# A change to a kernel

A Trainium2 kernel in Tile for eight cores. Each change is traced through the code before it is run; then its result is given, and at the end why.

## The inputs

From the reference program:

~~~python
D_MODEL = 2048
BATCH = 1
SEQ = 512
DEPTH = 1
CHUNK = 64
D_MIX = D_MODEL
D_CONV = D_MIX // 2
CONV_GROUPS = 8
CONV_WIDTH = 3
D_GLA_V = D_MIX - D_CONV
GLA_HEADS = 4
GLA_DV = D_GLA_V // GLA_HEADS
GLA_DK = GLA_DV // 2
D_GLA_K = GLA_HEADS * GLA_DK
GATE_RANK = 16
GATE_NORMALIZER = 16.0
D_FF = 4 * D_MODEL
EPS = 1e-6
IN_SIZES = (D_CONV, D_CONV, D_CONV, D_GLA_K, D_GLA_K, D_GLA_V, D_GLA_V, GATE_RANK)
D_IN = sum(IN_SIZES)
kernel_name = "hymba_conv_gla_sqrelu_block"
_drawn_inputs = setup_float32
def setup_float32(seed: int = 0) -> dict:
    key = jax.random.key(0)
    ks = jax.random.split(key, 14)
    f32 = jnp.float32
    nrm = lambda k, shape, s: jax.random.normal(k, shape, f32) * s
    gain = lambda k, shape: 1.0 + 0.02 * jax.random.normal(k, shape, f32)
    return {
        "x": jax.random.normal(ks[0], (BATCH, SEQ, D_MODEL), f32),
        "norm1_g": gain(ks[1], (DEPTH, D_MODEL)),
        "w_in": nrm(ks[2], (DEPTH, D_MODEL, D_IN), D_MODEL ** -0.5),
        "w_gate_up": nrm(ks[3], (DEPTH, GATE_RANK, D_GLA_K), GATE_RANK ** -0.5),
        "b_gate": nrm(ks[4], (DEPTH, D_GLA_K), 0.1),
        "conv_w": nrm(ks[5], (DEPTH, D_CONV, CONV_WIDTH), CONV_WIDTH ** -0.5),
        "conv_norm_g": gain(ks[6], (DEPTH, D_CONV)),
        "gla_norm_g": gain(ks[7], (DEPTH, GLA_DV)),
        "w_out": nrm(ks[8], (DEPTH, D_MIX, D_MODEL), D_MIX ** -0.5),
        "norm2_g": gain(ks[9], (DEPTH, D_MODEL)),
        "w_ff1": nrm(ks[10], (DEPTH, D_MODEL, D_FF), D_MODEL ** -0.5),
        "w_ff2": nrm(ks[11], (DEPTH, D_FF, D_MODEL), D_FF ** -0.5),
        "norm_f_g": gain(ks[12], (D_MODEL,)),
    }
def setup_float32(seed=0):
    import zlib
    import numpy as np
    out = dict(_drawn_inputs(seed))
    spreads = {}
    factors = {'b_gate': 3.608,
     'conv_norm_g': 4.672,
     'gla_norm_g': 7.89,
     'norm2_g': 3.511,
     'norm_f_g': 2.913}
    for name, (base, spread) in spreads.items():
        noise = np.random.default_rng([zlib.crc32(name.encode()), seed]).standard_normal(out[name].shape)
        drawn = base * np.exp(spread * noise) if base else spread * noise
        out[name] = __import__('jax').numpy.asarray(drawn.astype(out[name].dtype))
    for name, factor in factors.items():
        out[name] = (out[name] * factor).astype(out[name].dtype)
    return out
def setup_inputs():
    return {k: jnp.asarray(v).astype(jnp.bfloat16) for k, v in setup_float32(0).items()}
~~~

## The kernel

This version passes the check below.

~~~python
import math
from concourse import mybir
import concourse.bass as bass
C8 = ("core_a", "core_b", "hbm")
C4 = ("core_b", "hbm")
BF = mybir.dt.bfloat16
F32 = mybir.dt.float32
ACT = mybir.ActivationFunctionType
OP = mybir.AluOpType
EPS = 1e-6
def input_shard_spec():
    return {
        "w_gate_up": (None, None, C4),
        "b_gate": (None, C4),
        "conv_w": (None, C4, None),
        "conv_norm_g": (None, C4),
        "w_out": (None, None, C8),
        "norm2_g": (None, C8),
        "w_ff1": (None, None, C8),
        "w_ff2": (None, None, C8),
        "norm_f_g": (C8,),
    }
def kernel(tc, ins, outs):
    nc = tc.nc
    out = outs[0]
    groups = [list(range(8))]
    x = ins["x"][0]
    w_in = ins["w_in"][0].rearrange("(k p) n -> p k n", p=128)
    pid = nc.sync.partition_id()
    pid_v = nc.vector.partition_id()
    with tc.sbuf_pool(name="sb", bufs=1) as sb, tc.sbuf_pool(name="wk", bufs=2) as wk, tc.tile_pool(
        name="ps", bufs=1, space=bass.MemoryType.PSUM
    ) as pp:
        def bank(tag, bufs, dt=F32, n=512):
            return pp.tile([128, n], dt, name=tag, tag=tag, bufs=bufs)
        nc.scalar.preload_act_table_set("natural_log_exp_and_others")
        def share(tag, shape, name, dt=BF):
            return sb.tile(shape, dt, name=name, tag=tag)
        xs2 = [share(f"x_{i}", [128, 2, 2048], f"x{i}") for i in range(2)]
        xs = [xs2[i // 2][:, i % 2, :] for i in range(4)]
        w_qk = share("w2_0", [128, 2, 16, 128], "w_qk")
        w_v = share("w2_1", [128, 16, 256], "w_v")
        w_og = share("w2_2", [128, 16, 256], "w_og")
        w_a = sb.tile([128, 16, 32], BF, name="w_a")
        vec = sb.tile([22, 128], BF, name="vec")
        cw_b = sb.tile([128, 2, 3], BF, name="cw_b")
        wg = sb.tile([128, 128], BF, name="wg")
        bg = sb.tile([1, 128], BF, name="bg")
        gf_b = sb.tile([128, 256], BF, name="gf_b")
        x_own = sb.tile([128, 4, 256], BF, name="x_own")
        w_o = sb.tile([128, 16, 256], BF, name="w_o")
        w1 = [share(f"w1_{i}", [128, 16, 256], f"w1_{i}") for i in range(4)]
        w2 = []
        def ldx(i):
            nc.sync.dma_start(out=xs[i], in_=x[i * 128 : (i + 1) * 128, :])
        def ldw(dst, off, n):
            for s in (0, 8):
                nc.sync.dma_start(out=dst[:, s : s + 8, :], in_=w_in[:, s : s + 8, bass.ds(off, n)])
        hi = pid // 4
        nc.gpsimd.memset(w_a[:], 0.0)
        nc.gpsimd.memset(wg[:], 0.0)
        ldx(0)
        ldx(1)
        nc.sync.dma_start(out=vec[0:16, :], in_=ins["norm1_g"][0].rearrange("(k p) -> k p", p=128))
        nc.sync.dma_start(out=vec[16:18, :], in_=ins["norm2_g"][0].rearrange("(k p) -> k p", p=128))
        nc.sync.dma_start(out=vec[18:20, :], in_=ins["conv_norm_g"][0].rearrange("(k p) -> k p", p=128))
        nc.sync.dma_start(out=vec[20:22, :], in_=ins["gla_norm_g"][0].rearrange("(k p) -> k p", p=128))
        ldw(w_v, 4096 - hi * 3072 + (pid % 4) * 256, 256)
        ldw(w_qk[:, 1], 3584 - hi * 1408 + (pid % 4) * (hi * 128 + 128), 128)
        nc.sync.dma_start(out=w_a[:, :, 0:16], in_=w_in[:, :, 6144:6160])
        ldx(2)
        ldx(3)
        for j in range(4):
            nc.sync.dma_start(out=wg[32 * j : 32 * j + 16, :], in_=ins["w_gate_up"][0])
        nc.sync.dma_start(out=bg[:], in_=ins["b_gate"][:, :])
        nc.sync.dma_start(out=cw_b[:], in_=ins["conv_w"][0].rearrange("(m p) k -> p m k", p=128))
        ldw(w_qk[:, 0], 3072 - hi * 1024 + (pid % 4) * (hi * 128 + 128), 128)
        ldw(w_og, 5120 - hi * 5120 + (pid % 4) * 256, 256)
        wo_v = ins["w_out"][0].rearrange("(k p) n -> p k n", p=128)
        bulk = []
        def ldb(out, in_):
            d = nc.sync.dma_start(out=out, in_=in_)
            if len(bulk) >= 2:
                after(d, bulk[-2])
            bulk.append(d)
            return d
        def after(d, e):
            tc.add_manual_dep(
                d.ins,
                e.ins.name,
                mybir.DependencyInfo(mybir.DependencyClass.Sync, mybir.DependencyReason.DATA),
                reason="pace",
            )
        def ldb4(dst, src):
            for s in range(0, 16, 4):
                ldb(dst[:, s : s + 4, :], src[:, s : s + 4, :])
        ldb4(w_o, wo_v)
        xo_v = x.rearrange("(a p) n -> p a n", p=128)
        for t in (0, 2):
            ldb(x_own[:, t : t + 2, :], xo_v[:, t : t + 2, bass.ds(pid * 256, 256)])
        w1_v = ins["w_ff1"][0].rearrange("(k p) n -> p k n", p=128)
        for i in range(4):
            ldb4(w1[i], w1_v[:, :, i * 256 : (i + 1) * 256])
        nc.sync.dma_start(out=gf_b[:], in_=ins["norm_f_g"][:].unsqueeze(0).broadcast_to([128, 256]))
        w2_v = ins["w_ff2"][0].rearrange("(r f j p) n -> f j p r n", r=8, f=4, j=2)
        def load_w2(gate):
            for f in range(4):
                w2.append(share(f"w2_{f}", [128, 2, 8, 256], f"w2_{f}"))
                for j in range(2):
                    d = ldb(w2[f][:, j], w2_v[f, j])
                    if f + j == 0:
                        after(d, gate)
        identz = sb.tile([128, 384], BF, name="identz")
        ident = identz[:, 128:256]
        ones_m = sb.tile([128, 128], BF, name="ones_m")
        tri = sb.tile([128, 128], F32, name="tri")
        blk = sb.tile([128, 2], F32, name="blk")
        epst = sb.tile([128, 1], F32, name="epst")
        U = sb.tile([128, 2, 514], F32, name="U")
        lns = sb.tile([128, 1], F32, name="lns")
        ones_b = sb.tile([1, 128], BF, name="ones_b")
        g = nc.gpsimd
        def fill_where_zero(t, pattern, base, cm, fill, n):
            g.affine_select(
                out=t, in_=t, pattern=pattern, base=base, channel_multiplier=cm, compare_op=OP.not_equal, fill=fill
            )
        g.memset(identz[:], 0.0)
        fill_where_zero(ident[:], [[-1, 128]], 0, 1, 1.0, 128)
        g.memset(epst[:], EPS)
        g.memset(ones_m[:], 1.0 / 128)
        g.memset(tri[:], 1.0 / 16)
        g.affine_select(
            out=tri[:], in_=tri[:], pattern=[[-1, 128]], base=0, channel_multiplier=1, compare_op=OP.is_gt, fill=0.0
        )
        g.memset(tri[64:128, 0:64], 0.0)
        g.memset(blk[:], 0.0)
        g.memset(blk[0:64, 0:1], 1.0 / 16)
        g.memset(blk[64:128, 1:2], 1.0 / 16)
        g.memset(U[:, :, 0:2], 0.0)
        g.memset(lns[:], -0.5 * math.log(128.0))
        g.memset(ones_b[:], 1.0)
        cols = sb.tile([128, 22], F32, name="cols")
        cw = sb.tile([128, 2, 3], F32, name="cw")
        wz = sb.tile([128, 256], BF, name="wz")
        nc.vector.memset(wz[:], 0.0)
        wps = bank("sm", 4)
        for _ in range(22):
            nc.tensor.matmul(wps[:, 0:256], wz[:, 0:128], wz[:], start=True, stop=True)
        wout = sb.tile([128, 1], F32, name="wout")
        nc.vector.tensor_copy(out=wout[:], in_=wps[:, 0:1])
        vps = bank("sm", 4, BF, 1024)
        nc.tensor.transpose(vps[:, 0:22], vec[:, :], ident[0:22, 0:22])
        nc.vector.tensor_copy(out=cols[:], in_=vps[:, 0:22])
        g1c = cols[:, 0:16]
        def rs(dst, src, scale, bias=0.0):
            n = src.shape[0]
            nc.scalar.activation(dst, src, ACT.Ln, bias=epst[0:n, :], scale=scale)
            nc.scalar.activation(dst, dst, ACT.Exp, scale=-0.5, bias=bias)
        uT = [share(f"uT_{h}", [128, 16, 256], f"uT{h}") for h in range(2)]
        def stats(i):
            junk = wk.tile([128, 2048], BF, name="junk", tag="junk", bufs=2)
            ss = wk.tile([128, 1], F32, name="ss")
            sb_ = wk.tile([128, 1], F32, name="ssb")
            nc.scalar.activation(junk[:, 0:1088], xs[i][:, 0:1088], ACT.Square, accum_out=ss[:])
            nc.vector.scalar_tensor_tensor(
                out=junk[:, 1088:],
                in0=xs[i][:, 1088:],
                scalar=1.0,
                in1=xs[i][:, 1088:],
                op0=OP.mult,
                op1=OP.mult,
                accum_out=sb_[:],
            )
            nc.vector.tensor_tensor(out=ss[:], in0=ss[:], in1=sb_[:], op=OP.add)
            r = wk.tile([128, 1], F32, name="rstd")
            rs(r[:], ss[:], 1.0 / 2048)
            dg = wk.tile([128, 128], BF, name="diag", bufs=4)
            nc.vector.tensor_scalar(out=dg[:], in0=ident[:], scalar1=r[:], scalar2=None, op0=OP.mult)
            return dg
        def transp(i, dg, tags, act):
            h, t = i // 2, i % 2
            for kq in range(4):
                ps = bank(tags[kq % len(tags)], 4)
                for j in range(4):
                    k = 4 * kq + j
                    nc.tensor.matmul(
                        ps[:, j * 128 : j * 128 + 128], xs[i][:, k * 128 : (k + 1) * 128], dg[:], start=True, stop=True
                    )
                dst = uT[h][:, 4 * kq : 4 * kq + 4, t * 128 : t * 128 + 128]
                if kq in act:
                    for j in range(4):
                        k = 4 * kq + j
                        nc.scalar.activation(
                            dst[:, j, :], ps[:, j * 128 : j * 128 + 128], ACT.Identity, scale=g1c[:, k : k + 1]
                        )
                else:
                    nc.vector.tensor_tensor(
                        out=dst,
                        in0=ps[:].rearrange("p (j t) -> p j t", j=4),
                        in1=g1c[:, 4 * kq : 4 * kq + 4].unsqueeze(2).broadcast_to([128, 4, 128]),
                        op=OP.mult,
                    )
        def colblock(h, w, mid=None):
            ps = bank("mm", 4)[:, 0:256]
            for k in range(16):
                if k == 8 and mid:
                    mid()
                nc.tensor.matmul(ps, w[:, k, :], uT[h][:, k, :], start=k == 0, stop=k == 15)
            return ps
        def t256(name):
            return wk.tile([128, 256], F32, name=name, tag="t256", bufs=12)
        def t512(name):
            return wk.tile([128, 2, 256], F32, name=name, tag="t512", bufs=2)
        def two(ap):
            return ap.rearrange("p (m t) -> p m t", m=2)
        wv2 = [w_v[:, :, 0:128], w_v[:, :, 128:256]]
        wo2 = [w_og[:, :, 0:128], w_og[:, :, 128:256]]
        qk_s = [sb.tile([128, 2, 256], BF, name=f"qk_s{h}") for h in range(2)]
        v_s = [sb.tile([128, 2, 256], BF, name=f"v_s{h}") for h in range(2)]
        ys = [sb.tile([128, 2, 512], BF, name=f"ys{h}") for h in range(2)]
        S = share("S_X1", [128, 8, 256], "S", F32)
        Sb = {}
        hi_v = pid_v // 4
        def do_v(h, m, mid=None):
            ps = colblock(h, wv2[m], mid)
            nc.scalar.copy(v_s[h][:, m, :], ps)
        def do_qk(h, m, mid=None):
            ps = colblock(h, w_qk[:, m], mid)
            if m == 0:
                nc.scalar.copy(qk_s[h][:, m, :], ps)
            else:
                nc.vector.tensor_copy(out=qk_s[h][:, m, :], in_=ps)
        st = [{}, {}]
        def gla_a(h):
            aps = bank("sm", 4)[:, 0:256]
            for j in range(4):
                for k in range(4):
                    nc.tensor.matmul(
                        aps[32 * j : 32 * j + 32, :], w_a[:, 4 * j + k, :], uT[h][:, 4 * j + k, :], start=k == 0, stop=k == 3
                    )
            aT = wk.tile([128, 256], BF, name="aT")
            nc.vector.tensor_copy(out=aT[:], in_=aps)
            st[h]["aT"] = aT
        def gla_g(h):
            aT = st[h]["aT"]
            G = bank("sm", 4)[:, 0:256]
            for t in range(2):
                gt = G[:, t * 128 : t * 128 + 128]
                nc.tensor.matmul(gt, aT[:, t * 128 : t * 128 + 128], wg[:], start=True, stop=False)
                nc.tensor.matmul(gt, ones_b[:], bg[:], start=False, stop=True)
            la = t256("la")
            tmp = t256("tmp")
            nc.scalar.activation(tmp[:], G, ACT.Abs)
            nc.scalar.activation(tmp[:], tmp[:], ACT.Exp, scale=-1.0)
            nc.scalar.activation(tmp[:], tmp[:], ACT.Ln, bias=1.0)
            nc.vector.scalar_tensor_tensor(out=la[:], in0=G, scalar=0.0, in1=tmp[:], op0=OP.min, op1=OP.subtract)
            st[h]["la"] = la
        def gla_t(h):
            tp = bank("sm", 4, BF, 1024)
            for t in range(2):
                sl = slice(t * 128, t * 128 + 128)
                nc.tensor.transpose(tp[:, 384 * t : 384 * t + 128], qk_s[h][:, 1, sl], ident)
                for m in range(2):
                    nc.tensor.transpose(
                        tp[:, 384 * t + 128 * (m + 1) : 384 * t + 128 * (m + 2)], v_s[h][:, m, sl], ident
                    )
            tp3 = tp[:, 0:768].rearrange("p (t c) -> p t c", t=2)
            vt = wk.tile([128, 2, 256], BF, name="vt")
            nc.scalar.copy(vt[:], tp3[:, :, 128:384])
            st[h].update(vt=vt, tp3=tp3)
        def gla_d(h):
            la, tp3 = st[h]["la"], st[h]["tp3"]
            D = bank("sm", 4)
            nc.tensor.matmul(D[:, 0:256], tri[:], la[:], start=True, stop=True)
            for t in range(2):
                nc.tensor.matmul(
                    D[:, 256 + 2 * t : 258 + 2 * t], la[:, t * 128 : t * 128 + 128], blk[:], start=True, stop=True
                )
            ex = wk.tile([128, 260], F32, name="ex")
            nc.scalar.activation(ex[:], D[:, 0:260], ACT.Exp)
            kd = wk.tile([128, 2, 128], BF, name="kd")
            nc.vector.tensor_tensor(
                out=kd[:], in0=tp3[:, :, 0:128], in1=ex[:, 0:256].rearrange("p (t c) -> p t c", t=2), op=OP.mult
            )
            st[h].update(ex=ex, kd=kd)
        def gla_s(h):
            kd, vt, ex = st[h]["kd"], st[h]["vt"], st[h]["ex"]
            kvp = [bank("sm", 4), bank("sm", 4)]
            for c in range(4):
                r0 = c % 2 * 64
                nc.tensor.matmul(
                    kvp[c % 2][:, c // 2 * 256 : c // 2 * 256 + 256],
                    kd[r0 : r0 + 64, c // 2, :],
                    vt[r0 : r0 + 64, c // 2, :],
                    start=True,
                    stop=True,
                )
            Sb = wk.tile([128, 4, 256], BF, name=f"Sb{h}", tag="Sb")
            for c in range(4):
                n = 4 * h + c
                src = kvp[c % 2][:, c // 2 * 256 : c // 2 * 256 + 256]
                if n == 0:
                    nc.vector.tensor_copy(out=S[:, 0, :], in_=src)
                else:
                    nc.vector.scalar_tensor_tensor(
                        out=S[:, n, :],
                        in0=S[:, n - 1, :],
                        scalar=ex[:, 256 + c : 257 + c],
                        in1=src,
                        op0=OP.mult,
                        op1=OP.add,
                    )
                if c % 2:
                    nc.scalar.copy(Sb[:, c - 1 : c + 1, :], S[:, n - 1 : n + 1, :])
            st[h]["Sb"] = Sb
        def do_conv(h, m):
            if h + 1 == m + 0 and m == 1:
                nc.vector.tensor_copy(out=cw[:], in_=cw_b[:])
            o = 256 * h
            eng = nc.vector
            eng.tensor_tensor(out=U[:, m, 2 + o : 258 + o], in0=qk_s[h][:, m, :], in1=v_s[h][:, m, :], op=OP.mult)
            cv = t256(f"cv{h}{m}")
            st[h][f"cv{m}"] = cv
            eng.tensor_scalar(
                out=cv[:], in0=U[:, m, o + 2 : o + 258], scalar1=cw[:, m, 2:3], scalar2=None, op0=OP.mult
            )
            for j in (1, 0):
                eng.scalar_tensor_tensor(
                    out=cv[:],
                    in0=U[:, m, o + j : o + j + 256],
                    scalar=cw[:, m, j : j + 1],
                    in1=cv[:],
                    op0=OP.mult,
                    op1=OP.add,
                )
        def gla_o(h):
            op = bank("sm", 4)
            for c in range(4):
                for m in range(2):
                    nc.tensor.matmul(
                        op[:, m * 256 + c * 64 : m * 256 + c * 64 + 64],
                        st[h]["Sb"][:, c, m * 128 : m * 128 + 128],
                        qk_s[h][:, 0, c * 64 : c * 64 + 64],
                        start=True,
                        stop=True,
                    )
            sq = wk.tile([128, 2, 256], BF, name="osq", tag="sq")
            nc.scalar.activation(sq[:], two(op[:]), ACT.Square)
            st[h].update(op=op, osq=sq)
        def gla_n(h):
            op, sq = st[h]["op"], st[h]["osq"]
            sp = bank("sm", 4)[:, 0:256]
            for m in range(2):
                nc.tensor.matmul(sp, ones_m[:], sq[:, m, :], start=m == 0, stop=m == 1)
            ro = t256("ro")
            rs(ro[:], sp, 0.5 / 128.0, bias=lns[:])
            for m in range(2):
                oR = t256(f"oR{h}{m}")
                nc.vector.scalar_tensor_tensor(
                    out=oR[:],
                    in0=op[:, m * 256 : m * 256 + 256],
                    scalar=cols[:, 20 + m : 21 + m],
                    in1=ro[:],
                    op0=OP.mult,
                    op1=OP.mult,
                )
                st[h][f"oR{m}"] = oR
        def do_og(h, m, mid=None):
            ps = colblock(h, wo2[m], mid)
            cv = st[h][f"cv{m}"]
            m_ = t256("og_m")
            nc.vector.tensor_scalar(out=m_[:], in0=ps, scalar1=-80.0, scalar2=None, op0=OP.max)
            nc.vector.tensor_tensor(out=cv[:], in0=cv[:], in1=ps, op=OP.mult)
            sq = wk.tile([128, 256], BF, name="csq", tag="csq")
            nc.scalar.activation(sq[:], cv[:], ACT.Square)
            nc.scalar.activation(m_[:], m_[:], ACT.Exp, scale=-1.0)
            st[h][f"og{m}"] = ps, m_, sq
        def og_ms(h, m):
            ps, m_, sq = st[h][f"og{m}"]
            cv, oR = st[h][f"cv{m}"], st[h][f"oR{m}"]
            ms = bank("sm", 4)[:, 0:256]
            nc.tensor.matmul(ms, ones_m[:], sq[:], start=True, stop=True)
            rc = t256("rc")
            rs(rc[:], ms, 1.0)
            nc.scalar.activation(m_[:], m_[:], ACT.Ln, bias=1.0)
            nc.scalar.activation(m_[:], m_[:], ACT.Exp, scale=-1.0)
            nc.vector.tensor_tensor(out=oR[:], in0=oR[:], in1=ps, op=OP.mult)
            nc.vector.scalar_tensor_tensor(
                out=ys[h][:, bass.ds(1 - hi_v, 1), m * 256 : m * 256 + 256].rearrange("p o t -> p (o t)"),
                in0=cv[:],
                scalar=cols[:, 18 + m : 19 + m],
                in1=rc[:],
                op0=OP.mult,
                op1=OP.mult,
            )
            nc.vector.tensor_tensor(
                out=ys[h][:, bass.ds(hi_v, 1), m * 256 : m * 256 + 256].rearrange("p o t -> p (o t)"),
                in0=oR[:],
                in1=m_[:],
                op=OP.mult,
            )
        seq = iter(range(100))
        def allgather(dst, src, pattern):
            with tc.collective(
                replica_groups=groups, shared_outs=[dst], sems=1, stream=f"s{next(seq)}"
            ) as cc:
                (recv,) = cc.sems
                inc = cc.remote_dma_broadcast_einops(dst, src, remote_sem=recv, repeat=pattern)
                cc.wait_inc(recv, inc, acquire=[dst])
        def alltoall(dst, src, pattern, sizes=None):
            with tc.collective(
                replica_groups=groups, shared_outs=[dst], sems=1, stream=f"s{next(seq)}"
            ) as cc:
                (recv,) = cc.sems
                inc = cc.remote_dma_broadcast_einops(dst, src, remote_sem=recv, rearrange=pattern, sizes=sizes)
                cc.wait_inc(recv, inc, acquire=[dst])
        yall = {}
        xall = {}
        x1g = [sb.tile([128, 2, 256], BF, name=f"x1g{h}") for h in range(2)]
        x1r = [sb.tile([128, 2, 256], BF, name=f"x1r{h}") for h in range(2)]
        ss1 = [sb.tile([128, 2], F32, name=f"ss1_{h}") for h in range(2)]
        ss8 = [sb.tile([128, 8, 2], F32, name=f"ss8_{h}") for h in range(2)]
        r2 = [sb.tile([128, 2], F32, name=f"r2_{h}") for h in range(2)]
        X1 = share("S_X1", [128, 4, 256], "X1", F32)
        def e1(h):
            yall[h] = share(f"gat{h}", [128, 8, 2, 256], f"yall{h}")
            allgather(yall[h][:].rearrange("p r c f -> p r (c f)"), ys[h][:, 0, :], "R p f -> S p R f")
        def p2(h):
            ps = bank("mm", 4)
            for m in range(2):
                pm = ps[:, m * 256 : m * 256 + 256]
                for c in range(2):
                    for r in range(8):
                        nc.tensor.matmul(
                            pm,
                            w_o[:, (r + 4) % 8 * 2 + c, m * 128 : m * 128 + 128],
                            yall[h][:, r, c, :],
                            start=c + r == 0,
                            stop=False,
                        )
                for t in range(2):
                    nc.tensor.matmul(
                        pm,
                        x_own[:, 2 * h + t, m * 128 : m * 128 + 128],
                        identz[:, 128 - 128 * t : 384 - 128 * t],
                        start=False,
                        stop=t == 1,
                    )
            for m in range(2):
                pm = ps[:, m * 256 : m * 256 + 256]
                nc.scalar.activation(x1g[h][:, m, :], pm, ACT.Identity, scale=cols[:, 16 + m : 17 + m])
            nc.vector.tensor_copy(out=x1r[h][:], in_=two(ps[:]))
        def e2(h):
            xall[h] = share(f"gat{2 - 2 * h}", [128, 8, 2, 256], f"xall{h}")
            allgather(xall[h][:], x1g[h][:], "R p c f -> S p R c f")
        def resid(h):
            tp = bank("sm", 4, BF, 1024)
            for t in range(2):
                for m in range(2):
                    nc.tensor.transpose(
                        tp[:, 256 * t + 128 * m : 256 * t + 128 * m + 128], x1r[h][:, m, t * 128 : t * 128 + 128], ident
                    )
            X = X1[:, 2 * h : 2 * h + 2, :]
            nc.vector.tensor_copy(out=X, in_=tp[:, 0:512].rearrange("p (t c) -> p t c", t=2))
            for t in range(2):
                junk = wk.tile([128, 256], BF, name="junk2", tag="csq")
                nc.scalar.activation(junk[:], X[:, t, :], ACT.Square, accum_out=ss1[h][:, t : t + 1])
            allgather(ss8[h][:], ss1[h][:], "R p c -> S p R c")
            nc.vector.tensor_reduce(
                out=r2[h][:], in_=ss8[h][:].rearrange("p r t -> p t r"), axis=mybir.AxisListType.X, op=OP.add
            )
            nc.vector.tensor_scalar(
                out=r2[h][:], in0=r2[h][:], scalar1=1.0 / 2048, scalar2=EPS, op0=OP.mult, op1=OP.add
            )
            nc.vector.reciprocal(out=r2[h][:], in_=r2[h][:])
        aT2 = [sb.tile([128, 8, 256], BF, name=f"aT2_{h}") for h in range(2)]
        aall = [[], []]
        atags = [["uT_0", "uT_1", "x_0", "x_1"], ["w1_0", "w1_1", "w1_2", "w1_3"]]
        def p3(h, fp):
            ps = bank("mm", 4)
            for j in range(2):
                f = 2 * fp + j
                for k in range(16):
                    nc.tensor.matmul(
                        ps[:, j * 256 : j * 256 + 256],
                        w1[fp][:, k, j * 128 : j * 128 + 128],
                        xall[h][:, k // 2, k % 2, :],
                        start=k == 0,
                        stop=k == 15,
                    )
            rl = t512("rl")
            nc.scalar.activation(rl[:], two(ps[:]), ACT.Relu)
            e = nc.vector.tensor_tensor(out=aT2[h][:, 2 * fp : 2 * fp + 2, :], in0=rl[:], in1=rl[:], op=OP.mult)
            al = share(atags[h][fp], [128, 8, 2, 256], f"aall{h}{fp}")
            aall[h].append(al)
            allgather(al[:], aT2[h][:, 2 * fp : 2 * fp + 2, :], "R p c f -> S p R c f")
            return e
        ftags = ["gat1", "gat2", "gat0", "gat1"]
        def p4(i):
            h, t = i // 2, i % 2
            ps = bank("mm", 4)[:, 0:256]
            for fp in range(4):
                for j in range(2):
                    for r in range(8):
                        nc.tensor.matmul(
                            ps,
                            aall[h][fp][:, r, j, t * 128 : t * 128 + 128],
                            w2[fp][:, j, r, :],
                            start=fp + j + r == 0,
                            stop=fp == 3 and j == 1 and r == 7,
                        )
            x2 = t256("x2")
            nc.vector.scalar_tensor_tensor(
                out=x2[:], in0=ps, scalar=r2[h][:, t : t + 1], in1=X1[:, i, :], op0=OP.mult, op1=OP.add
            )
            ss = wk.tile([128, 1], F32, name="ss2")
            fin = wk.tile([128, 258], BF, name="fin", bufs=2)
            junk = wk.tile([128, 256], BF, name="junk2", tag="csq")
            nc.scalar.activation(junk[:], x2[:], ACT.Square, accum_out=ss[:])
            nc.vector.tensor_tensor(out=fin[:, 0:256], in0=x2[:], in1=gf_b[:], op=OP.mult)
            nc.vector.tensor_copy(out=fin[:, 256:257], in_=ss[:])
            nc.vector.tensor_tensor(out=fin[:, 257:258], in0=ss[:], in1=fin[:, 256:257], op=OP.subtract)
            fall = share(ftags[i], [128, 8, 258], f"fall{i}")
            allgather(fall[:], fin[:], "R p c -> S p R c")
            tot = wk.tile([128, 1], F32, name="tot")
            nc.vector.tensor_reduce(
                out=tot[:], in_=fall[:, :, 256:258], axis=mybir.AxisListType.XY, op=OP.add
            )
            rf = wk.tile([128, 1], F32, name="rf")
            rs(rf[:], tot[:], 1.0 / 2048)
            fo = wk.tile([128, 8, 256], BF, name="fo", tag="junk", bufs=2)
            nc.vector.tensor_scalar(
                out=fo[:, 0:4, :], in0=fall[:, 0:4, 0:256], scalar1=rf[:], scalar2=None, op0=OP.mult
            )
            nc.vector.tensor_scalar(
                out=fo[:, 4:5, :], in0=fall[:, 4:5, 0:256], scalar1=rf[:], scalar2=None, op0=OP.mult
            )
            nc.scalar.activation(fo[:, 5:8, :], fall[:, 5:8, 0:256], ACT.Identity, scale=rf[:])
            for c in range(2):
                nc.sync.dma_start(
                    out=out[0, i * 128 : i * 128 + 128, c * 1024 : c * 1024 + 1024],
                    in_=fo[:, 4 * c : 4 * c + 4, :].rearrange("p r c -> p (r c)"),
                )
        with tc.manual_schedule(engines={mybir.EngineType.PE}):
            d0 = stats(0)
            transp(0, d0, ["mm"], (1,))
            d1 = stats(1)
            transp(1, d1, ["sm"], (1, 3))
            do_v(0, 0)
            do_v(0, 1)
            do_qk(0, 1)
            gla_a(0)
            d2 = stats(2)
            transp(2, d2, ["mm"], (1,))
            gla_g(0)
            gla_t(0)
            do_conv(0, 1)
            d3 = stats(3)
            transp(3, d3, ["mm"], (1,))
            do_qk(0, 0, lambda: gla_d(0))
            do_og(0, 1, lambda: gla_s(0))
            do_conv(0, 0)
            do_og(0, 0, lambda: gla_o(0))
            do_v(1, 0, lambda: (gla_n(0), og_ms(0, 1)))
            do_v(1, 1, lambda: og_ms(0, 0))
            e1(0)
            do_qk(1, 1)
            gla_a(1)
            do_conv(1, 1)
            do_qk(1, 0, lambda: gla_g(1))
            do_conv(1, 0)
            gla_t(1)
            p2(0)
            e2(0)
            gla_d(1)
            do_og(1, 0, lambda: gla_s(1))
            do_og(1, 1, lambda: gla_o(1))
            gla_n(1)
            og_ms(1, 0)
            og_ms(1, 1)
            e1(1)
            resid(0)
            p3(0, 0)
            gate = p3(0, 1)
            load_w2(gate)
            p2(1)
            e2(1)
            p3(0, 2)
            resid(1)
            p3(0, 3)
            for f in range(4):
                p3(1, f)
            for i in range(4):
                p4(i)
~~~

## The check

Each version is built for the chip and then run in the instruction-level simulator with its race detector on. The run must end, and the outputs must be finite and agree with the reference within bounds. A version can fail by a data race, a semaphore race, a deadlock, NaN or inf, wrong values, a read of memory that it has not written, or a refusal by the build. The simulator fills memory that was never written with NaN and refuses most reads of bytes that still belong to an earlier tile. Tile gives a tile its slot at its first write; tiles of one tag take their slots in the order in which the code first writes them, while other ready work may be reordered; a deadlock over slots is found when the kernel is built.

## Change 1, to the kernel above

~~~diff
--- before.py
+++ after.py
@@ -146,18 +146,15 @@
         wps = bank("sm", 4)
         for _ in range(22):
             nc.tensor.matmul(wps[:, 0:256], wz[:, 0:128], wz[:], start=True, stop=True)
-        wout = sb.tile([128, 1], F32, name="wout")
-        nc.vector.tensor_copy(out=wout[:], in_=wps[:, 0:1])
         vps = bank("sm", 4, BF, 1024)
         nc.tensor.transpose(vps[:, 0:22], vec[:, :], ident[0:22, 0:22])
-        nc.vector.tensor_copy(out=cols[:], in_=vps[:, 0:22])
         g1c = cols[:, 0:16]
         def rs(dst, src, scale, bias=0.0):
             n = src.shape[0]
             nc.scalar.activation(dst, src, ACT.Ln, bias=epst[0:n, :], scale=scale)
             nc.scalar.activation(dst, dst, ACT.Exp, scale=-0.5, bias=bias)
         uT = [share(f"uT_{h}", [128, 16, 256], f"uT{h}") for h in range(2)]
-        def stats(i):
+        def stats_sq(i):
             junk = wk.tile([128, 2048], BF, name="junk", tag="junk", bufs=2)
             ss = wk.tile([128, 1], F32, name="ss")
             sb_ = wk.tile([128, 1], F32, name="ssb")
@@ -171,35 +168,42 @@
                 op1=OP.mult,
                 accum_out=sb_[:],
             )
+            return ss, sb_
+        def stats_r(ss, sb_):
             nc.vector.tensor_tensor(out=ss[:], in0=ss[:], in1=sb_[:], op=OP.add)
             r = wk.tile([128, 1], F32, name="rstd")
             rs(r[:], ss[:], 1.0 / 2048)
             dg = wk.tile([128, 128], BF, name="diag", bufs=4)
-            nc.vector.tensor_scalar(out=dg[:], in0=ident[:], scalar1=r[:], scalar2=None, op0=OP.mult)
+            nc.scalar.activation(dg[:], ident[:], ACT.Identity, scale=r[:])
             return dg
-        def transp(i, dg, tags, act):
-            h, t = i // 2, i % 2
+        def tr_mm(i, dg, tag):
+            pss = []
             for kq in range(4):
-                ps = bank(tags[kq % len(tags)], 4)
+                ps = bank(tag, 4)
                 for j in range(4):
                     k = 4 * kq + j
                     nc.tensor.matmul(
                         ps[:, j * 128 : j * 128 + 128], xs[i][:, k * 128 : (k + 1) * 128], dg[:], start=True, stop=True
                     )
-                dst = uT[h][:, 4 * kq : 4 * kq + 4, t * 128 : t * 128 + 128]
-                if kq in act:
-                    for j in range(4):
-                        k = 4 * kq + j
-                        nc.scalar.activation(
-                            dst[:, j, :], ps[:, j * 128 : j * 128 + 128], ACT.Identity, scale=g1c[:, k : k + 1]
-                        )
-                else:
-                    nc.vector.tensor_tensor(
-                        out=dst,
-                        in0=ps[:].rearrange("p (j t) -> p j t", j=4),
-                        in1=g1c[:, 4 * kq : 4 * kq + 4].unsqueeze(2).broadcast_to([128, 4, 128]),
-                        op=OP.mult,
-                    )
+                pss.append(ps)
+            return pss
+        def tr_ev(i, pss, kq, act=False):
+            h, t = i // 2, i % 2
+            ps = pss[kq]
+            dst = uT[h][:, 4 * kq : 4 * kq + 4, t * 128 : t * 128 + 128]
+            if act:
+                for j in range(4):
+                    k = 4 * kq + j
+                    nc.scalar.activation(
+                        dst[:, j, :], ps[:, j * 128 : j * 128 + 128], ACT.Identity, scale=g1c[:, k : k + 1]
+                    )
+            else:
+                nc.vector.tensor_tensor(
+                    out=dst,
+                    in0=ps[:].rearrange("p (j t) -> p j t", j=4),
+                    in1=g1c[:, 4 * kq : 4 * kq + 4].unsqueeze(2).broadcast_to([128, 4, 128]),
+                    op=OP.mult,
+                )
         def colblock(h, w, mid=None):
             ps = bank("mm", 4)[:, 0:256]
             for k in range(16):
@@ -314,10 +318,10 @@
                     nc.scalar.copy(Sb[:, c - 1 : c + 1, :], S[:, n - 1 : n + 1, :])
             st[h]["Sb"] = Sb
         def do_conv(h, m):
-            if h + 1 == m + 0 and m == 1:
-                nc.vector.tensor_copy(out=cw[:], in_=cw_b[:])
+            eng = nc.gpsimd
+            if h == 0 and m == 1:
+                eng.tensor_copy(out=cw[:], in_=cw_b[:])
             o = 256 * h
-            eng = nc.vector
             eng.tensor_tensor(out=U[:, m, 2 + o : 258 + o], in0=qk_s[h][:, m, :], in1=v_s[h][:, m, :], op=OP.mult)
             cv = t256(f"cv{h}{m}")
             st[h][f"cv{m}"] = cv
@@ -365,8 +369,10 @@
                     op1=OP.mult,
                 )
                 st[h][f"oR{m}"] = oR
-        def do_og(h, m, mid=None):
-            ps = colblock(h, wo2[m], mid)
+        def og_mm(h, m, mid=None):
+            st[h][f"ogps{m}"] = colblock(h, wo2[m], mid)
+        def og_p(h, m):
+            ps = st[h][f"ogps{m}"]
             cv = st[h][f"cv{m}"]
             m_ = t256("og_m")
             nc.vector.tensor_scalar(out=m_[:], in0=ps, scalar1=-80.0, scalar2=None, op0=OP.max)
@@ -466,6 +472,7 @@
                 junk = wk.tile([128, 256], BF, name="junk2", tag="csq")
                 nc.scalar.activation(junk[:], X[:, t, :], ACT.Square, accum_out=ss1[h][:, t : t + 1])
             allgather(ss8[h][:], ss1[h][:], "R p c -> S p R c")
+        def resid_b(h):
             nc.vector.tensor_reduce(
                 out=r2[h][:], in_=ss8[h][:].rearrange("p r t -> p t r"), axis=mybir.AxisListType.X, op=OP.add
             )
@@ -509,6 +516,9 @@
                             start=fp + j + r == 0,
                             stop=fp == 3 and j == 1 and r == 7,
                         )
+            return ps
+        def p4_x2(i, ps):
+            h, t = i // 2, i % 2
             x2 = t256("x2")
             nc.vector.scalar_tensor_tensor(
                 out=x2[:], in0=ps, scalar=r2[h][:, t : t + 1], in1=X1[:, i, :], op0=OP.mult, op1=OP.add
@@ -522,6 +532,8 @@
             nc.vector.tensor_tensor(out=fin[:, 257:258], in0=ss[:], in1=fin[:, 256:257], op=OP.subtract)
             fall = share(ftags[i], [128, 8, 258], f"fall{i}")
             allgather(fall[:], fin[:], "R p c -> S p R c")
+            return fall
+        def p4_out(i, fall):
             tot = wk.tile([128, 1], F32, name="tot")
             nc.vector.tensor_reduce(
                 out=tot[:], in_=fall[:, :, 256:258], axis=mybir.AxisListType.XY, op=OP.add
@@ -529,60 +541,86 @@
             rf = wk.tile([128, 1], F32, name="rf")
             rs(rf[:], tot[:], 1.0 / 2048)
             fo = wk.tile([128, 8, 256], BF, name="fo", tag="junk", bufs=2)
-            nc.vector.tensor_scalar(
-                out=fo[:, 0:4, :], in0=fall[:, 0:4, 0:256], scalar1=rf[:], scalar2=None, op0=OP.mult
-            )
-            nc.vector.tensor_scalar(
-                out=fo[:, 4:5, :], in0=fall[:, 4:5, 0:256], scalar1=rf[:], scalar2=None, op0=OP.mult
-            )
-            nc.scalar.activation(fo[:, 5:8, :], fall[:, 5:8, 0:256], ACT.Identity, scale=rf[:])
+            nc.scalar.activation(fo[:, 6:8, :], fall[:, 6:8, 0:256], ACT.Identity, scale=rf[:])
+            for r in (0, 4):
+                n = 4 - r // 2
+                nc.vector.tensor_scalar(
+                    out=fo[:, r : r + n, :], in0=fall[:, r : r + n, 0:256], scalar1=rf[:], scalar2=None, op0=OP.mult
+                )
             for c in range(2):
                 nc.sync.dma_start(
                     out=out[0, i * 128 : i * 128 + 128, c * 1024 : c * 1024 + 1024],
                     in_=fo[:, 4 * c : 4 * c + 4, :].rearrange("p r c -> p (r c)"),
                 )
-        with tc.manual_schedule(engines={mybir.EngineType.PE}):
-            d0 = stats(0)
-            transp(0, d0, ["mm"], (1,))
-            d1 = stats(1)
-            transp(1, d1, ["sm"], (1, 3))
+        order = {mybir.EngineType.PE, mybir.EngineType.Activation, mybir.EngineType.DVE}
+        with tc.manual_schedule(engines=order):
+            q = stats_sq(0)
+            d0 = stats_r(*q)
+            q = stats_sq(1)
+            nc.vector.tensor_copy(out=cols[:], in_=vps[:, 0:22])
+            t0 = tr_mm(0, d0, "mm")
+            tr_ev(0, t0, 0)
+            d1 = stats_r(*q)
+            tr_ev(0, t0, 1, True)
+            tr_ev(0, t0, 2)
+            t1 = tr_mm(1, d1, "sm")
+            tr_ev(0, t0, 3)
+            tr_ev(1, t1, 0)
+            tr_ev(1, t1, 1, True)
+            tr_ev(1, t1, 2)
+            tr_ev(1, t1, 3, True)
             do_v(0, 0)
             do_v(0, 1)
+            q = stats_sq(2)
             do_qk(0, 1)
+            do_conv(0, 1)
             gla_a(0)
-            d2 = stats(2)
-            transp(2, d2, ["mm"], (1,))
+            d2 = stats_r(*q)
+            t2 = tr_mm(2, d2, "mm")
+            q = stats_sq(3)
             gla_g(0)
             gla_t(0)
-            do_conv(0, 1)
-            d3 = stats(3)
-            transp(3, d3, ["mm"], (1,))
+            for kq in range(4):
+                tr_ev(2, t2, kq)
+            d3 = stats_r(*q)
+            t3 = tr_mm(3, d3, "mm")
+            tr_ev(3, t3, 0)
             do_qk(0, 0, lambda: gla_d(0))
-            do_og(0, 1, lambda: gla_s(0))
             do_conv(0, 0)
-            do_og(0, 0, lambda: gla_o(0))
+            tr_ev(3, t3, 1)
+            tr_ev(3, t3, 3, True)
+            tr_ev(3, t3, 2)
+            og_mm(0, 1, lambda: gla_s(0))
+            og_p(0, 1)
+            og_mm(0, 0)
+            gla_o(0)
+            og_p(0, 0)
             do_v(1, 0, lambda: (gla_n(0), og_ms(0, 1)))
             do_v(1, 1, lambda: og_ms(0, 0))
             e1(0)
             do_qk(1, 1)
+            do_conv(1, 1)
             gla_a(1)
-            do_conv(1, 1)
             do_qk(1, 0, lambda: gla_g(1))
             do_conv(1, 0)
             gla_t(1)
+            gla_d(1)
             p2(0)
             e2(0)
-            gla_d(1)
-            do_og(1, 0, lambda: gla_s(1))
-            do_og(1, 1, lambda: gla_o(1))
+            gla_s(1)
+            og_mm(1, 0)
+            og_p(1, 0)
+            og_mm(1, 1, lambda: gla_o(1))
+            og_p(1, 1)
+            resid(0)
             gla_n(1)
             og_ms(1, 0)
             og_ms(1, 1)
             e1(1)
-            resid(0)
             p3(0, 0)
             gate = p3(0, 1)
             load_w2(gate)
+            resid_b(0)
             p2(1)
             e2(1)
             p3(0, 2)
@@ -590,5 +628,11 @@
             p3(0, 3)
             for f in range(4):
                 p3(1, f)
+            resid_b(1)
+            fa = {}
             for i in range(4):
-                p4(i)
+                ps = p4(i)
+                if i:
+                    p4_out(i - 1, fa[i - 1])
+                fa[i] = p4_x2(i, ps)
+            p4_out(3, fa[3])
~~~

### Trace

1. Diff, in order.
 - `wout` and its copy out of `wps` go; the `cols` copy moves into the schedule (tag "sm").
 - `stats` splits into `stats_sq` and `stats_r`; `dg` is now built by ScalarE.
 - `transp` splits into `tr_mm` (four banks of one tag) and `tr_ev`.
 - `do_conv` moves to `nc.gpsimd` (`U`, `cw`, `cv`, `qk_s`, `v_s`).
 - `do_og` splits into `og_mm` and `og_p`; `resid` into `resid` and `resid_b`; `p4` into `p4`, `p4_x2` and `p4_out`.
 - The output split becomes 0:4, 4:6 and 6:8.
 - `manual_schedule` now fixes PE, ACT and DVE order, and the calls are rearranged.

2. `wps` without a reader. Its 22 matmuls all use `start=True`, and nothing reads the result. `wout` itself was never read either, so an unread tile was already present. The slot comes free after the matmuls.

3. `cols`. The only write is `nc.vector.tensor_copy(out=cols[:], in_=vps[:, 0:22])`, after `stats_sq(1)`. The first reader is `tr_ev(0, t0, 0)`, two calls later, through `g1c`; later readers are `p2`, `gla_n` and `og_ms`. The write precedes every read in traced order.

4. `nc.scalar.activation(dg[:], ident[:], ACT.Identity, scale=r[:])`: SBUF in and out, fp32 `[128,1]` scale. The Trainium skill's page on ScalarE activation LUTs gives `func(scale * in + bias)` with pointer scales and lists identity among the functions in every set. This yields diag(rstd) as before.

5. Transposes and slots in fixed order.
 - "sm": `wps` 0, `vps` 1, `t1[0]` 2, `t1[1]` 3. `t1[2]` takes the `wps` slot and `t1[3]` the `vps` slot, whose `cols` copy is earlier on DVE.
 - "mm": `t0` fills four; `do_v(0,0)`, `do_v(0,1)` and `do_qk(0,1)` take slots that `tr_ev(0, …)` freed earlier. `tr_mm(2)` needs `t0[3]` and those three, all evacuated above it. `tr_mm(3)` needs all of `t2`, which the loop over `kq` has read.
 - `do_qk(0,0)` needs one slot: `tr_ev(3, t3, 0)` stands before it. The rest of `t3` is evacuated before `og_mm(0,1)`.
 Coverage of `uT`: x tiles 0 and 1 in order 0,1,2,3; tile 2 by loop; tile 3 as 0,1,3,2. Every quarter is written before `do_v(1,0)`; half 0 is complete before `do_v(0,0)`.

6. Convolution on GpSimd. Operands are `qk_s`, `v_s`, `U`, `cw` and `cv`, all SBUF, so the PSUM ban is not touched. `do_conv(0,1)` runs after `do_v(0,1)` and `do_qk(0,1)`; `do_conv(0,0)` after `do_qk(0,0)`. `cw` is filled in the first call (`h == 0 and m == 1`), the same case as the old test. For h=1, o=256: reads of `U` start at column 256, and columns 256 and 257 come from the h=0 write of 2..257. Does the Pool order hold between cores? The Trainium skill's GPSIMD page says consecutive Pool instructions are no barrier between cores, but here every instruction stays on its own partitions, and Tile inserts semaphores. The skill does not say whether `scalar_tensor_tensor` is accepted on this engine; no printed line refuses it.

7. "t256", twelve buffers. h=0 makes cv01, la, tmp, cv00, two `og_m`, ro, oR00, oR01, rc, rc: eleven. cv11 is the twelfth, la for h=1 the thirteenth; cv01 was last read in `og_ms(0,1)`, above. In h=1 the long-lived ones are two cv, two `og_m` and two oR, below twelve.

8. "csq", two buffers. `og_p(1,0)` and `og_p(1,1)` each write one, and `og_ms` reads them later. Now `resid(0)` comes between, and its `junk2` also has `tag="csq"`. Does ACT, in fixed order, wait for ever?
 - ACT stops at the first `junk2` Square until csq for (1,0) is released. Its last reader is the matmul `nc.tensor.matmul(ms, ones_m[:], sq[:], …)` in `og_ms(1,0)`, on PE.
 - PE before that: the `resid` transposes (from `x1r[0]`, ready), then the two `sp` matmuls of `gla_n(1)`, whose `osq` Square is on ACT inside `gla_o(1)`, before `og_p(1,1)`, so done.
 - "sm" at that point: op, the `resid` tp, sp, ms for (1,0): four of four. The two `kvp` banks are free, since DVE finished reading them in `gla_s(1)`.
 - So ms for (1,0) needs nothing from ACT past the stop; csq frees, and the first `junk2` runs.
 - The second `junk2` can take the first one's slot, or csq of (1,1): its ms takes the tp bank, which DVE's X copy freed.
 The circular wait does not form when the order is kept per engine, as `engines=order` reads.

9. `X1` against `S` (tag "S_X1"). `resid(0)` moves ahead of `e1(1)`, but the last `S` accesses lie in `gla_s(1)`, earlier still. `x1r[0]` comes from `p2(0)`, earlier.

10. h=0 and h=1 banks held across calls. `og_mm(0,1)` and `og_mm(0,0)` hold two "mm" banks through `og_ms`; `do_v(1,0)` and `do_v(1,1)` use the other two. For h=1, `p2(0)` is evacuated, and the two og banks remain until `og_ms(1,1)`; no third "mm" is asked for in between. `gla_d(1)` before `p2(0)` frees its tp through `kd`.

11. Collectives. Order is now e1(0), e2(0), resid(0), e1(1), identical on all eight cores, each with its own stream and semaphore. `resid_b(0)` reads `ss8[0]` after the `acquire=[dst]` wait. `r2[0]` is set before `p4_x2(0)`, `r2[1]` by `resid_b(1)` before the p4 loop.

12. Tail. i=0: p4, x2. i=1: p4, out(0), x2(1). i=3: p4, out(2), x2(3), then out(3). `fall3` and `fall0` share gat1; `p4_out(0)` reads `fall0` well before `p4_x2(3)`. fall1 follows xall0 on gat2 and fall2 follows xall1 on gat0, both finished in `p3`. Two "mm" banks suffice. `fin` has two buffers, and fin 2 follows the finished send of fin 0.
 `fo`: ACT 6:8; r=0 gives n=4, 0:4; r=4 gives n=2, 4:6. All eight blocks are written before the stores.

13. No fault follows from the printed lines. The riskiest new access is `junk2` in `resid(0)` against the two live "csq" tiles; the ms matmul of `og_ms(1,0)`, reachable on PE without further ACT work, closes it. A residual doubt remains over the builder's treatment of that wait, and over the GpSimd operand forms. The forecast is a pass.

Verdict before the run: it passes the check (chance of passing: 72 in 100).

### Result

The version was refused by the build.

~~~text
ValueError: I-392: Engine Pool is invalid for TensorScalarPtr instruction. Must be DVE. A scalar_tensor_tensor runs only on the Vector engine (DVE), and the compiler refuses the program. Use nc.vector.scalar_tensor_tensor
~~~

## Trying a fix

The message refuses a TensorScalarPtr instruction on Pool and names `scalar_tensor_tensor` as the form that runs only on DVE. The change's line `eng = nc.gpsimd` in `do_conv` sets it off: the two `eng.scalar_tensor_tensor` calls for taps 1 and 0, legal while `eng` was `nc.vector`, now go to Pool. Step 6 doubted this form but did not find the refusal. A repair that keeps these taps on Pool must multiply and accumulate without that form. Moving these calls to `nc.vector` would return two of three taps to the engine that the change relieves. Elementwise `tensor_tensor` on Pool can do both with `cw` broadcast along the free dimension and a temporary for the product. The `tensor_scalar` of tap 2 also takes a pointer scalar, so it likely lowers to the same instruction name; it takes the same form. Every other `scalar_tensor_tensor` already names `nc.vector`.

~~~diff
--- before.py
+++ after.py
@@ -326,16 +326,14 @@
             cv = t256(f"cv{h}{m}")
             st[h][f"cv{m}"] = cv
-            eng.tensor_scalar(
-                out=cv[:], in0=U[:, m, o + 2 : o + 258], scalar1=cw[:, m, 2:3], scalar2=None, op0=OP.mult
-            )
-            for j in (1, 0):
-                eng.scalar_tensor_tensor(
-                    out=cv[:],
+            for j in (2, 1, 0):
+                tap = cv if j == 2 else t256("cvt")
+                eng.tensor_tensor(
+                    out=tap[:],
                     in0=U[:, m, o + j : o + j + 256],
-                    scalar=cw[:, m, j : j + 1],
-                    in1=cv[:],
-                    op0=OP.mult,
-                    op1=OP.add,
+                    in1=cw[:, m, j : j + 1].broadcast_to([128, 256]),
+                    op=OP.mult,
                 )
+                if j < 2:
+                    eng.tensor_tensor(out=cv[:], in0=cv[:], in1=tap[:], op=OP.add)
         def gla_o(h):
             op = bank("sm", 4)
~~~

Only `tensor_tensor` and `tensor_copy` remain on Pool in `do_conv`, so the named refusal cannot recur there. The products and sums stay in fp32. Each call adds two short-lived "t256" tiles; about nine longer-lived ones remain below the twelve buffers, and no SBUF is added. The remaining risks are the broadcast operand on Pool and a fault that the build had not reached, above all the wait of `junk2` for "csq" under the fixed ACT order. Chance of passing: 72 in 100.

The patched version passed the check.

The build accepts the broadcast `tensor_tensor` form on Pool and the run ends with values in bounds, though the patched version was not run on a chip. The patch cures the fault for the check and keeps all four convolutions on Pool; for taps 1 and 0 it gives up the fused multiply-add for two instructions and a temporary each. Replacing the tap 2 `tensor_scalar` was a precaution: no run shows that it would have been refused.

## Why change 1 failed

A `scalar_tensor_tensor` must be issued on the Vector engine. The rule comes from the build's message; the Trainium skill's GPSIMD page, cited in step 6 for the order between cores, bars Pool from PSUM, which is a rule about where operands lie and not about the instruction form. Four calls of `do_conv` with two such taps each make eight instructions that break the rule. Before the change, `eng = nc.vector` protected the same lines.

On a chip. The build refuses this version, so no program exists and nothing reaches a chip.

The trace in hindsight. Step 6 went wrong. It checked that the operands lie in SBUF, the order of calls and the columns of `U`, then met the deciding question and left it with "no printed line refuses it". Absence of a rule was taken as acceptance. The printed code did carry a hint: every `scalar_tensor_tensor` of the kernel before the change runs on the Vector engine, and the compute instructions on Pool are only `memset` and `affine_select`. The hint is not proof.

Step 13 repeated the doubt as "GpSimd operand forms" yet ranked `junk2` as the riskiest access.

Step 8 holds: ms for (1,0) finds a free "sm" bank beside op, tp and sp, because the `kvp` banks were released after the reads in `gla_s(1)`. Its finding of no circular wait agrees with the patched version, which leaves that order as it was and passes the build and the run.

To carry over. When a change moves a block to `nc.gpsimd`, check each instruction form in it against what that engine accepts, not only where its operands lie. A `scalar_tensor_tensor` is refused on Pool by the build, while `tensor_tensor` with a broadcast operand was accepted in the patched version.
